# A change to a kernel

A Trainium2 kernel in raw Bass. Each change is traced through the code before it is run; then its result is given, and at the end why.

## The inputs

From the reference program:

~~~python
D_MODEL = 1024
BATCH = 1
SEQ = 512
DEPTH = 1
PLE_DIM = 256
D_FF = 2816
N_HEADS = 8
N_KV_HEADS = 2
HEAD_DIM = 64
HEADS_PER_GROUP = N_HEADS // N_KV_HEADS
NSA_WIDTH = N_HEADS * HEAD_DIM
KV_WIDTH = N_KV_HEADS * HEAD_DIM
S5_WIDTH = D_MODEL - NSA_WIDTH
S5_GROUP = 16
S5_GROUPS = S5_WIDTH // S5_GROUP
S5_STATE = 64
CMP_LEN = 32
CMP_STRIDE = 16
CMP_HIDDEN = 256
SEL_BLOCK = 64
SEL_TOPK = 16
WINDOW = 512
Q_BLOCK = 128
ROPE_THETA = 10000.0
RMS_EPS = 1e-6
NEG = -1e30
BIG = 1e9
IN_COLS = NSA_WIDTH + 6 * KV_WIDTH + 3 * N_HEADS + S5_WIDTH
DEPTH_2 = 2
D_RG = D_MODEL
RG_HEADS = 8
RG_HEAD_DIM = D_RG // RG_HEADS
D_ML = D_MODEL
ML_HEADS = 4
ML_HEAD_DIM = D_ML // ML_HEADS
D_MIX = D_RG + D_ML
D_IN = 2 * D_RG + 3 * D_ML
CONV_WIDTH = 4
RG_C = 8.0
ML_CHUNK = 128
EPS = 1e-6
_drawn_inputs = setup_inputs
def setup_inputs(seed=0):
    out = dict(first_inputs(seed))
    for name, value in second_inputs(seed + 1).items():
        if name != "x":
            out[name + "_2"] = value
    return out
def setup_inputs(seed=0):
    import zlib
    import numpy as np
    out = dict(_drawn_inputs(seed))
    spreads = {}
    factors = {'norm_ffn1': 2.755,
     'norm_mix': 3.773,
     'cmp_pe_k': 8.0,
     'cmp_pe_v': 3.057,
     's5_a_re': 64.0,
     's5_a_im': 2.874,
     's5_log_dt': 2.899,
     's5_b_re': 4.05,
     's5_b_im': 4.067,
     's5_c_re': 4.102,
     's5_c_im': 4.021,
     's5_b_glu': 8.0,
     'norm_ffn2': 3.112,
     'norm_ple': 6.803,
     'norm_g_2': 8.0,
     'rg_conv_b_2': 5.302,
     'rg_w_a_2': 2.871,
     'rg_b_a_2': 23.766,
     'rg_b_x_2': 8.0,
     'ml_conv_b_2': 8.0,
     'ml_w_if_2': 8.0,
     'ml_norm_g_2': 8.0,
     'final_g_2': 8.15}
    for name, (base, spread) in spreads.items():
        noise = np.random.default_rng([zlib.crc32(name.encode()), seed]).standard_normal(out[name].shape)
        drawn = base * np.exp(spread * noise) if base else spread * noise
        out[name] = jnp.asarray(drawn.astype(out[name].dtype))
    for name, factor in factors.items():
        out[name] = (out[name] * factor).astype(out[name].dtype)
    return out
~~~

## The kernel

This version passes the check below. Parts that the changes do not touch are left out, as marked.

~~~python
import itertools
from contextlib import ExitStack
import numpy as np
import concourse.bass as bass
from concourse import mybir
ALU = mybir.AluOpType
ACT = mybir.ActivationFunctionType
F32 = mybir.dt.float32
F32R = mybir.dt.float32r
AXX = mybir.AxisListType.X
P = 128
T = 512
# ... lines 13 to 42 left out
def plan():
# ... lines 44 to 58 left out
    for c, tiles in enumerate((range(3), range(3, 8))):
        out.append(("w_ple", c, 1024, True))
        out.extend(("w_pg", m, 1024, True) for m in tiles)
    for l in range(2):
        for part in (0, 2, 1):
            out.extend(("w_in2", 40 * l + 8 * part + m, 1024, True) for m in range(8))
# ... lines 65 to 67 left out
        out.extend(("w_in2", 40 * l + 8 * part + m, 1024, True) for part in (3, 4) for m in range(8))
# ... lines 69 to 71 left out
    def __init__(self, sem, step=1):
        self.sem, self.step, self.n, self.value, self.dry = sem, step, 0, {}, True
    def up(self, *name):
        self.n += self.step
        self.value[name] = self.n
        return self.sem, self.step
    def at(self, *name):
        if not name:
            return self.sem, max(self.value.values(), default=self.step)
        if self.dry:
            return self.sem, self.value.get(name, self.step)
        return self.sem, self.value[name]
# ... lines 84 to 88 left out
    def then_inc(self, sem, n):
        return self
# ... lines 91 to 93 left out
    def wait_ge(self, sem, value):
        if value > self.seen.get(sem.name, 0):
            self.seen[sem.name] = value
            if self.e is not None:
                self.e.wait_ge(sem, value)
# ... lines 99 to 133 left out
M_, A_, S_ = ALU.mult, ALU.add, ALU.subtract
FFNS = {"a": ("n1", "mix"), "b": ("n2", "ple")}
OUT2 = out2_order()
def s5_order():
    for b in range(-1, 9):
# ... lines 139 to 144 left out
            yield "drive", b + 1, 0
            yield "drive", b + 1, 1
        if 0 <= b < 8:
            yield ("rest",)
# ... lines 149 to 154 stand in the diff
        return itertools.islice(s5, n)
    for m in range(4):
        yield "u", m
    yield ("rt",)
    yield from some(2)
    for i in range(8):
# ... lines 161 to 166 stand in the diff
        if i == 3:
            yield "positions", 0
            yield "pairs", 1
        if i in (3, 4):
            yield "turn", i - 1
        if i > 5:
            yield "turn", i - 2
        if i >= 4:
            yield "squeeze", 0, i - 4
        yield from some(3)
    yield "positions", 1
# ... lines 178 to 183 stand in the diff
        if z == 0:
            yield "compressed", 0
    yield ("gates",)
    work = [(i, kind, qt) for i in range(4) for kind in (1, 2) for qt in range(4)]
    closing = []
    for n in range(34):
        if closing:
            yield ("values", *closing.pop(0))
        if n > 1:
# ... lines 193 to 196 left out
            if qt == 3:
                closing += [(i, kind, part) for part in range(2)]
# ... lines 199 to 204 left out
        if n == 4:
            yield "compressed", 1
        if 1 < n < 9:
            yield "weigh", n - 2
# ... lines 209 to 231 left out
def program(nc, D, out):
    ctx = ExitStack()
    with ctx:
        def sem(name):
            return ctx.enter_context(nc.semaphore(name))
        at = [0]
# ... lines 238 to 247 left out
        TMP = tiles_(sb("TMP", 4 * T))
# ... lines 249 to 286 left out
        COS, SIN, IDENT, ONES, ROT = (const(n) for n in ("cos", "sin", "ident", "ones", "rot"))
# ... lines 288 to 291 left out
        def ar(at, *shape):
            n = int(np.prod(shape))
            assert at + n <= NAR, (at, shape)
            v = AR[:, at:at + n]
            if len(shape) == 2:
                v = v.rearrange("p (a b) -> p a b", b=shape[1])
            if len(shape) == 3:
                v = v.rearrange("p (a b c) -> p a b c", b=shape[1], c=shape[2])
            return v
        P_, A, V, G = Sig(sem("s_pe_done")), Sig(sem("s_act_done")), Sig(sem("s_dve_done")), Sig(sem("s_pool_done"))
# ... lines 302 to 305 left out
        X = {}
        def loaded(name):
            if name not in X:
                X[name] = Sig(sem("s_" + name), 16)
# ... lines 310 to 316 stand in the diff
        place_of = {}
        nth = 0
        for k, (name, i, n, split) in enumerate(order):
            place_of[name, i] = (k, nth if split else None, n)
            nth += split
        splits = [(name, i) for name, i, n, split in order if split]
        def split_order():
# ... lines 324 to 326 left out
            for used in range(1, len(order) + 1):
                done += order[used - 1][3]
                ready = []
                while nxt < len(splits) and place_of[splits[nxt]][0] < used + NSLOT and nxt < done + NW:
                    ready.append(splits[nxt])
# ... lines 332 to 348 left out
        ring = []
        def take(pe, *name):
            b, sig, by = ring.pop(0)
            if sig is not None:
                pe.wait_ge(*sig.at(*by))
            bank_of[name] = b
            return PS[b], b
        def give(b, sig, *by):
            ring.append((b, sig, by))
        def bank(*name):
            return PS[bank_of.get(name, 0)]
# ... lines 360 to 379 left out
            return SMALL[:, 16 * i:16 * i + 16]
        V_ = [ar(10240 + 1024 * i, 2, T) for i in range(2)]
        XAp = ar(12288, 2, T)
        XBp = ar(19456, 16, 2, 31)
        CEf = ar(12288, 1024)
        CE = CEf.rearrange("p (a b c) -> p a b c", b=8, c=32)
        CEa = CEf.rearrange("p (a c) -> p a c", c=32)[:, :, 0:31]
        Q = ar(13312, 4, T)
        KC, KSL, KW, VCT = (AR[:, 15360 + T * i:15360 + T * (i + 1)] for i in range(4))
        ROPE_TO = (KC, VCT, KSL, KW, Q[:, 0, :], Q[:, 1, :], Q[:, 2, :], Q[:, 3, :])
        VT = ar(17408, 4, 256)
        GT, GX = ar(18432, 4, 24), ar(18528, 4, 24)
        CM, CS = ar(18624, 32), ar(18656, 32)
        HIDc = ar(18688, 2, 64)
# ... lines 394 to 399 stand in the diff
        E1, E3 = ar(19040, 2, 4).rearrange("p a (z j) -> p a z j", j=2), ar(19056, 2, 2)
        HALF_B = ar(20512, 4)
        TURN = ar(20448, 4, 16).rearrange("p (a z) t -> p a z t", z=2)
        RT = ar(19064, 4)
        WK2, WV2 = ar(19072, 2, 128), ar(19328, 2, 64)
        PTb = [HX[:, 2048 * i:2048 * i + 2048].rearrange("p (k t) -> p k t", t=T) for i in range(3)] + [TMP]
        PB = HX[:, 6144:8192].rearrange("p (a t) -> p a t", t=T)
        PTC = [KC, VCT]
# ... lines 408 to 439 left out
        OG = [TMP[:, 0, :], TMP[:, 1, :], SQ[:, 0, :], SQ[:, 1, :], RS, RR, TMP[:, 2, :], TMP[:, 3, :]]
# ... lines 441 to 451 left out
        def head_em(h):
            return TMP[:, 2 + h % 2, :]
# ... lines 454 to 474 left out
        def pe_program(e):
            pe = PE(e)
            ring[:] = [(b, None, ()) for b in range(7)]
            def mm(o, l, r, start, stop):
                return pe.matmul(o, l, r, start=start, stop=stop, skip_group_check=True)
# ... lines 480 to 493 left out
            def tile(name, i, xh, xl, ready):
                ps, b = take(pe, name, i)
# ... lines 496 to 499 left out
            def colsum(st):
                pe.wait_ge(*G.at("sq", st, 7))
                pe.wait_ge(*loaded("consts").at())
# ... lines 503 to 505 left out
            def s5_weights():
                for z, src in enumerate((ATr, ATi)):
                    ps, b = take(pe, "s5_a", z)
                    pe.wait_ge(*V.at("s5_at"))
                    for y4 in range(4):
                        t = pe.transpose(ps[:, P * y4:P * y4 + P], src[:, 4 * y4:4 * y4 + 4, :].rearrange("p a b -> p (a b)"), IDENT)
                    t.then_inc(*P_.up("s5_a", z))
                    give(b, V, "s5_a", z)
                ps, b = take(pe, "s5_thru")
# ... lines 515 to 546 left out
            def w_out(m, ks, first, last):
                hi, lo = rows(hi_of("w_out", m), P), rows(lo_of("w_out", m), P)
                o = w_out_banks[m][0][:, :]
                for k in ks:
                    pe.wait_ge(*HI.at("w_out", m))
                    pe.wait_ge(*A.at("part", k))
# ... lines 553 to 555 left out
                for k in ks:
                    pe.wait_ge(*V.at("part", k))
# ... lines 558 to 561 left out
            for step, *at_ in mix_order():
                if step == "u":
                    give(w_in(at_[0]), V, "u", at_[0])
                elif step == "rt":
                    ps, b = take(pe, "rt")
                    pe.wait_ge(*V.at("rs", "mix"))
                    for j in range(4):
                        t = pe.transpose(ps[:, P * j:P * j + P], RS[:, P * j:P * j + P], IDENT)
# ... lines 570 to 572 left out
                elif step == "drive":
                    b, j = at_
                    y4 = b // 2
                    if j == 0:
                        bs = [take(pe, "drive", 2 * b + x) for x in range(2)]
# ... lines 578 to 580 left out
                        for half, (even, odd) in enumerate(((SAr, SBr), (SAi, SBi))):
                            for e, w in enumerate((even, odd)):
                                for x, (ps, _) in enumerate(bs):
                                    r = slice(32 * (2 * (b % 2) + x), 32 * (2 * (b % 2) + x) + 32)
# ... lines 585 to 588 left out
                elif step == "read":
                    b, = at_
                    y4, r = b // 2, slice(64 * (b % 2), 64 * (b % 2) + 64)
                    ps, bY = take(pe, "read", b)
                    pe.wait_ge(*V.at("s5_thru", 3))
                    mm(ps[slice(64 - r.start, 128 - r.start), 0:HT], THRU[r, y4, r], U[r, y4, 0:HT], True, False)
# ... lines 595 to 615 left out
                                    t = mm(o[:, 1:HT], w[:, t16, :], x[:, 0:HT - 1], False, z == 3)
                    t.then_inc(*P_.up("read", b))
                    give(bY, V, "read", b)
                elif step == "qk":
# ... lines 620 to 631 stand in the diff
                        hc_banks[z] = [take(pe, "squeeze", z, mt) for mt in range(2)]
                    name = ("wk1", "wv1")[z]
                    w = rows(raw_of(name, c), 256)
                    pe.wait_ge(*raw_in(name, c))
                    pe.wait_ge(*V.at("positions", z))
                    for mt in range(2):
                        for i in range(4):
                            ii = 4 * c + i
                            t = mm(hc_banks[z][mt][0][:, 0:62], w[:, i, P * mt:P * mt + P],
                                   XBp[:, ii, :, :].rearrange("p g c -> p (g c)"), ii == 0, ii == 15)
                    t.then_inc(*P_.up(name, c))
                    if c == 3:
                        for mt in range(2):
                            give(hc_banks[z][mt][1], A, "hidc", z, mt)
                elif step == "compressed":
                    z, = at_
                    ps, b = take(pe, "compressed", z)
                    pe.wait_ge(*A.at("hidc", z, 1))
                    pe.wait_ge(*loaded("small_w").at())
                    if z == 0:
                        for mt in range(2):
                            t = mm(ps[:, 0:62], WK2[:, mt, :], HIDc[:, mt, 0:62], mt == 0, mt == 1)
                    else:
                        for g in range(2):
                            for mt in range(2):
                                t = mm(ps[0:31, 64 * g:64 * g + 64], HIDc[:, mt, 31 * g:31 * g + 31], WV2[:, mt, :], mt == 0, mt == 1)
                    t.then_inc(*P_.up("compressed", z))
                    give(b, A, "compressed", z)
                elif step == "v":
                    z, tt = at_
                    if (z, tt) == (0, 0):
                        for j in range(4):
                            v_banks[j] = take(pe, "v", j)
# ... lines 665 to 679 left out
                elif step == "weigh" and at_[0] < 4:
                    qt, = at_
                    bs = [take(pe, "weigh", qt, hf) for hf in range(2)]
                    pe.wait_ge(*G.at("turn", 7))
                    pe.wait_ge(*A.at("compressed", 0))
                    ts = {}
                    for i in range(4):
                        for hf, (ps, b) in enumerate(bs):
                            r = slice(64 * hf, 64 * hf + 64)
                            ts[hf] = mm(ps[:, 32 * i:32 * i + 31], Q[r, i, P * qt:P * qt + P], KCC[r, 31 * hf:31 * hf + 31], True, True)
                    for hf, (ps, b) in enumerate(bs):
                        ts[hf].then_inc(*P_.up("weigh", qt, hf))
                        give(b, V, "weigh", qt, hf)
                elif step == "scores":
# ... lines 694 to 696 left out
                    bs = [take(pe, "scores", i, kind, qt, hf) for hf in range(2)]
                    pe.wait_ge(*G.at("turn", 3))
                    pe.wait_ge(*G.at("turn", 4 + i))
                    for hf in range(2):
                        r = slice(64 * hf, 64 * hf + 64)
# ... lines 702 to 706 left out
                elif step == "flip":
                    i, kind, qt = at_
                    for hf in range(2):
                        ps, b = take(pe, "flip", i, kind, qt, hf)
                        u = (2 * (8 * i + 4 * (kind - 1) + qt) + hf) % 4
                        pe.wait_ge(*A.at("exp", i, kind, qt, hf))
                        for kb in range(qt + 1):
                            t = pe.transpose(ps[:, P * kb:P * kb + P], PB[:, u, P * kb:P * kb + P], IDENT)
                        t.then_inc(*P_.up("flip", i, kind, qt, hf))
                        give(b, V if i == 3 and hf else A, "flip", i, kind, qt, hf)
                elif step == "values":
                    i, kind, part = at_
                    n = 2 * (kind % 2)
                    if part == 0:
                        ps, b = take(pe, "shares", i, kind)
                        pe.wait_ge(*V.at("share", i, kind))
                        for qt in range(4):
                            for hf in range(2):
                                t = mm(ps[64 * hf:64 * hf + 64, P * qt:P * qt + P],
                                       SHARE[:, kind - 1, qt, hf:hf + 1].to_broadcast([P, 64]), IDENT, True, True)
                        t.then_inc(*P_.up("shares", i, kind))
                        give(b, A, "shares", i, kind)
                        out_bank[i, kind] = take(pe, "values", i, kind)
                    if part == 0 and kind == 2:
                        for hf in range(2):
                            ps, b = take(pe, "ptc", i, hf)
                            pe.wait_ge(*V.at("weigh", 6))
                            for qt in range(4):
                                t = pe.transpose(ps[0:31, P * qt:P * qt + P], CE[:, qt, 2 * i + hf, 0:31], IDENT)
                            t.then_inc(*P_.up("ptc", i, hf))
                            give(b, A, "ptc", i, hf)
                    if part == 1 and kind == 2:
                        ps, b = take(pe, "cmp", i)
                        pe.wait_ge(*A.at("compressed", 1))
                        for hf in range(2):
                            pe.wait_ge(*A.at("ptc", i, hf))
                            t = mm(ps[64 * hf:64 * hf + 64, :], VC[0:31, 64 * hf:64 * hf + 64], PTC[hf][0:31, :], True, True)
                        t.then_inc(*P_.up("cmp", i))
                        give(b, V, "with_cmp", i)
                    pe.wait_ge(*A.at("flip", i, kind, 3, 0))
                    pe.wait_ge(*(V if i == 3 else A).at("flip", i, kind, 3, 1))
                    pe.wait_ge(*A.at("vt", 3))
                    for kb in (2 * part, 2 * part + 1):
# ... lines 750 to 753 left out
                    t.then_inc(*P_.up("values", i, kind, part))
                    if part == 1:
                        give(out_bank[i, kind][1], V, "gated", i, kind)
                elif step == "glu":
                    m, = at_
                    ps, b = take(pe, "w_glu", m)
# ... lines 760 to 762 left out
                    for k in range(4):
                        t = mm(ps[:, :], w[:, k, :], U[:, k, :], k == 0, k == 3)
                    t.then_inc(*P_.up("w_glu", m))
# ... lines 766 to 771 stand in the diff
                    w_out(at_[0], (0, 1, 2), False, False)
            P_.name("mixed")
            P_.name("end", "mix")
            stat_free = next(r for r in ring if r[0] == 7)[1:]
            ring[:] = [r for r in ring if r[0] != 7]
            for m in range(KD):
                if m < 3:
                    w_out(m, (3,), False, True)
                else:
                    w_out_banks[m] = take(pe, "w_out", m)
# ... lines 782 to 785 left out
            for m in range(KD):
                if m in (0, 3):
                    c = m // 3
                    hi, lo = rows(hi_of("w_ple", c), T), rows(lo_of("w_ple", c), T)
                    for j in range(4):
                        w = slice(P * j, P * j + P)
                        ple_banks[4 * c + j] = ps, b = take(pe, "ple", 4 * c + j)
# ... lines 793 to 808 left out
            def square_sum(name, early, last, early_done, last_done):
                ps, b = take(pe, "square_sum", name)
# ... lines 811 to 818 left out
            def spread(name, at_):
                ps, b = take(pe, "spread", name)
                pe.wait_ge(*V.at("rstd", name))
                for j in range(4):
                    t = mm(ps[:, P * j:P * j + P], TOK[:, at_ + j:at_ + j + 1].to_broadcast([P, P]), IDENT, True, True)
# ... lines 824 to 829 left out
            square_sum("final", ACC2, TMP[:, 3, :], G.at("sq2", 6), A.at("sq2", 7))
            give(spread("final", 4), V, "scaled", 0, 7)
            give(spread("l0", 0), A, "rs_copy", 0)
            for l in range(2):
# ... lines 834 to 837 left out
                def proj(part, m):
                    return tile("w_in2", 40 * l + 8 * part + m, HNHk, HNLk, hn(st))
                def gates(hh):
                    for z in range(2):
                        ps, b = take(pe, "rg_gate", l, z, hh)
                        pe.wait_ge(*V.at("conv", l, hh))
                        pe.wait_ge(*loaded("rg_w").at(l))
# ... lines 845 to 847 left out
                bs = [take(pe, *c) for c in first]
# ... lines 849 to 873 left out
                for c in range(2):
                    for h in (2 * c, 2 * c + 1):
                        for z in range(2):
                            name = ("ml_wqk", 4 * l + 2 * z + c)
                            hi, lo = rows(hi_of(*name), 256), rows(lo_of(*name), 256)
                            for mt in range(2):
# ... lines 880 to 913 left out
                for c in range(2):
# ... lines 915 to 917 left out
                    pe.wait_ge(*loaded("w_if").at(l))
# ... lines 919 to 1018 left out
        def act_program(e):
            act = ACTe(e)
            todo = split_order()
            def hi_next(n=1):
                for name, i in itertools.chain(*itertools.islice(todo, n)):
# ... lines 1024 to 1027 left out
                    act.activation(hi_of(name, i), raw_of(name, i), ACT.Copy).then_inc(*HI.up(name, i))
            def load_x(k):
                act.dma_start(H[:, k:k + 1, :], D["xT"][:, k:k + 1, :]).then_inc(*loaded(f"x{k}").up())
            load_x(0)
            act.dma_start(VEC[:, :], D["vecs"]).then_inc(*loaded("vecs").up())
# ... lines 1033 to 1035 left out
            def h_of(st, k):
                return loaded(f"x{k}").at() if st == "n1" else V.at("h", st, k)
# ... lines 1038 to 1046 left out
            def post(st, gain, k):
                act.wait_ge(*h_of(st, k))
                act.wait_ge(*loaded("vecs").at())
                act.activation(HNH[:, k, :], H[:, k, :], ACT.Copy, scale=vec(gain, k)).then_inc(*A.up("hn", st, k))
# ... lines 1051 to 1059 left out
            def s5_params():
                dt, x, th, k, r, cs, sn, t1 = (sm(i) for i in range(8))
                act.wait_ge(*loaded("vecs").at())
# ... lines 1063 to 1073 left out
            def side(z, half, i):
# ... lines 1075 to 1083 left out
                elif (half, i) == (0, 1):
                    act.wait_ge(*loaded("c").at())
                    act.activation(STMP[:, 0:1024], CB, ACT.Silu).then_inc(*A.up("c_silu"))
            def ffn(z):
                st, nxt = FFNS[z]
                for half in range(2):
                    for mi in range(11):
# ... lines 1091 to 1095 left out
                        act.activation(TMP[:, q, :], TMP[:, q, :], ACT.Silu).then_inc(*A.up("silu", z, half, mi))
# ... lines 1097 to 1099 left out
                        act.activation(HIDH[:, mi, :], TMP[:, q, :], ACT.Copy).then_inc(*A.up("hid", z, half, mi))
# ... lines 1101 to 1113 left out
            act.dma_start(AR[:, 19072:19456], D["small_w"]).then_inc(*loaded("small_w").up())
            for step, *at_ in mix_order():
# ... lines 1116 to 1119 left out
                elif step == "rt":
                    act.wait_ge(*P_.at("rt"))
                    act.activation(RT, bank("rt")[:, :].rearrange("p (j x) -> p j x", j=4)[:, :, 0], ACT.Copy).then_inc(*A.up("rt"))
                    act.activation(MASK[:, 0:P], IDENT, ACT.Copy)
# ... lines 1124 to 1129 stand in the diff
                    act.wait_ge(*(G.at("turn", 0) if z == 0 else V.at("vct")))
                    if z:
                        act.wait_ge(*V.at("positions", 0))
                    for g in range(2):
                        act.dma_start(XAp[0:64, g, :], src[64 * g:64 * g + 64, :]).then_inc(*loaded("pairs").up())
                        act.dma_start(XAp[64:128, g, 0:T - 1], src[64 * g:64 * g + 64, 1:T]).then_inc(*loaded("pairs").up(z))
                elif step == "squeeze":
                    z, c = at_
                    hi_next()
                    for mt in range(2 if c == 3 else 0):
                        act.wait_ge(*P_.at(("wk1", "wv1")[z], 3))
                        if z:
                            act.wait_ge(*P_.at("compressed", 0))
                        act.activation(HIDc[:, mt, 0:62], bank("squeeze", z, mt)[:, 0:62], ACT.Gelu_apprx_tanh).then_inc(*A.up("hidc", z, mt))
                elif step == "compressed":
                    z, = at_
                    act.wait_ge(*P_.at("compressed", z))
                    if z == 0:
                        act.activation(KCC[:, 0:62], bank("compressed", 0)[:, 0:62], ACT.Copy).then_inc(*A.up("compressed", 0))
                    else:
                        act.activation(VC[0:31, :], bank("compressed", 1)[0:31, 0:128], ACT.Copy).then_inc(*A.up("compressed", 1))
                elif step == "v":
                    z, tt = at_
                    if z:
                        act.wait_ge(*P_.at("v", 1, tt))
                        act.wait_ge(*A.at("rt"))
                        ps = bank("v", tt)
                        act.activation(VT[:, tt, :], ps[:, 0:256], ACT.Copy, scale=RT[:, tt:tt + 1]).then_inc(*A.up("vt", tt))
                        act.activation(GX[:, tt, :], ps[:, 256:280], ACT.Copy, scale=RT[:, tt:tt + 1]).then_inc(*A.up("gx", tt))
# ... lines 1159 to 1163 left out
                elif step == "weigh" and at_[0] == 4:
                    act.wait_ge(*V.at("weigh", 4))
                    act.activation(CEa, CEa, ACT.Exp).then_inc(*A.up("weigh"))
# ... lines 1167 to 1174 left out
                elif step == "flip":
                    i, kind, qt = at_
                    n = 2 * (kind % 2)
                    for hf in range(1 if i == 3 else 2):
# ... lines 1179 to 1181 left out
                        act.activation(PTb[n + hf][:, 0:qt + 1, P * qt:P * qt + P],
                                       bank("flip", i, kind, qt, hf)[:, 0:P * (qt + 1)].rearrange("p (k t) -> p k t", t=P),
                                       ACT.Copy).then_inc(*A.up("flip", i, kind, qt, hf))
                elif step == "values":
                    i, kind, part = at_
                    if part == 0:
                        act.wait_ge(*P_.at("shares", i, kind))
                        act.activation(SHARES[kind - 1], bank("shares", i, kind)[:, :], ACT.Copy).then_inc(*A.up("shares", i, kind))
                        for hf in range(2 if kind == 2 else 0):
                            act.wait_ge(*P_.at("ptc", i, hf))
                            if i:
                                act.wait_ge(*P_.at("cmp", i - 1))
                            act.activation(PTC[hf][0:31, :], bank("ptc", i, hf)[0:31, :], ACT.Copy).then_inc(*A.up("ptc", i, hf))
                    elif i == 3 and kind == 2:
                        act.wait_ge(*V.at("o", 3))
                        act.activation(OH[:, 3, :], Q[:, 3, :], ACT.Copy).then_inc(*A.up("part", 3))
                elif step == "gelu":
                    for m in range(4):
                        act.wait_ge(*V.at("read", 2 * m + 1))
# ... lines 1201 to 1207 left out
                elif step == "s5_out":
                    m, = at_
                    act.wait_ge(*V.at("s5_out", m))
                    act.activation(pairs_of(OH[:, 4 + m, :]), in_order(U[:, m, :]), ACT.Copy, scale=0.5).then_inc(*A.up("part", 4 + m))
                elif step == "o_part":
# ... lines 1213 to 1215 left out
                    act.activation(OH[:, i, :], Q[:, i, :], ACT.Copy).then_inc(*A.up("part", i))
# ... lines 1217 to 1223 left out
            act.dma_start(PT_, D["pT"]).then_inc(*loaded("pT").up())
            for k in range(2):
                act.wait_ge(*loaded("pT").at())
                act.activation(PTH[:, k, :], PT_[:, k, :], ACT.Copy).then_inc(*A.up("pt", k))
            ffn("b")
            def ple_squares(m):
# ... lines 1230 to 1234 left out
                elif m == KD - 1:
# ... lines 1236 to 1238 left out
                    act.activation(TMP[:, 3, :], H[:, m, :], ACT.Square, scale=vec("norm_final", m)).then_inc(*A.up("sq2", m))
                else:
# ... lines 1241 to 1244 left out
                    act.activation(TMP[:, 2 + m % 2, :], H[:, m, :], ACT.Square, scale=vec("norm_final", m)).then_inc(*A.up("sq2", m))
            for m in range(KD):
# ... lines 1247 to 1252 left out
                act.activation(TMP[:, q, :], TMP[:, q, :], ACT.Sigmoid).then_inc(*A.up("ple", m))
# ... lines 1254 to 1262 left out
            def rs_copy(name, nth):
                act.wait_ge(*P_.at("spread", name))
                act.activation(RS, bank("spread", name)[:, :], ACT.Copy).then_inc(*A.up("rs_copy", nth))
            for l in range(2):
# ... lines 1267 to 1282 left out
                act.dma_start(AR[:, 2048:4096], D["rg_w"][l]).then_inc(*loaded("rg_w").up(l))
# ... lines 1284 to 1289 left out
                for hh in range(8):
# ... lines 1291 to 1296 left out
                    act.activation(XP[hh % 2][:, 3:515], bank("w_in2", 40 * l + hh)[:, :], ACT.Copy).then_inc(*A.up("xp", l, hh))
                    if hh > 2:
                        gates(hh - 3)
                for m in range(8):
# ... lines 1301 to 1305 left out
                    act.activation(XM[:, m, 3:515], bank("w_in2", 40 * l + 16 + m)[:, :], ACT.Copy).then_inc(*A.up("xm", l, m))
# ... lines 1307 to 1311 left out
                    act.activation(TMP[:, q, :], RX[:, m, :], ACT.Tanh, scale=ca).then_inc(*A.up("rg_tanh", l, m))
# ... lines 1313 to 1320 left out
                def xhi(m):
# ... lines 1322 to 1326 left out
                    act.activation(XHI[m], XC[:, m, :], ACT.Copy).then_inc(*A.up("xhi", l, m))
# ... lines 1328 to 1336 left out
                for h in range(4):
                    for z in range(2):
                        for mt in range(2):
# ... lines 1340 to 1342 left out
                            act.activation((Q2, K2)[z][:, m, :], bank("qk2", l, z, m)[:, :], ACT.Copy).then_inc(*A.up("qk2", l, z, m))
# ... lines 1344 to 1348 left out
                act.activation(GV, bank("gv", l)[:, 0:256].rearrange("p (a b) -> p a b", b=32), ACT.Copy).then_inc(*A.up("gv", l))
                def values(c):
                    for tt in range(4):
                        act.wait_ge(*P_.at("v2", l, tt, c))
                        act.wait_ge(*P_.at("qk2_done", l))
                        act.activation(V2[:, tt, T * c:T * c + T], bank("v2", l, tt, c)[:, :], ACT.Copy).then_inc(*A.up("v2", l, tt, c))
                if l == 0:
                    act.activation(ONE[:, :], ONES, ACT.Copy).then_inc(*A.up("one"))
# ... lines 1357 to 1377 left out
                act.activation(ET, bank("et", l)[:, :].rearrange("p (j h x) -> p j h x", j=4, h=4)[:, :, :, 0], ACT.Copy).then_inc(*A.up("et", l))
# ... lines 1379 to 1407 left out
                for m in range(8):
                    act.wait_ge(*G.at("rg_y", l, m))
                    act.wait_ge(*P_.at("cells", l))
                    act.activation(YRH[:, m, :], Y[:, m, :], ACT.Copy).then_inc(*A.up("yh", l, m))
# ... lines 1412 to 1422 left out
                for m in range(8):
                    act.wait_ge(*V.at("normed", l, m))
                    act.wait_ge(*P_.at("proj_done", l))
                    act.activation(HNH[:, m, :], Q2[:, m, :], ACT.Copy).then_inc(*A.up("yh", l, 8 + m))
# ... lines 1427 to 1440 left out
        def dve_program(e):
# ... lines 1442 to 1466 left out
            def s5_params():
# ... lines 1468 to 1519 left out
                dve.wait_ge(*loaded("s5_bc").at())
# ... lines 1521 to 1615 left out
            def ffn(z):
                st, nxt = FFNS[z]
                for half in range(2):
                    for mi in range(11):
# ... lines 1620 to 1626 left out
                        dve.tensor_tensor(TMP[:, q, :], bank("w13" + z, i)[:, :], RS, M_).then_inc(*V.up("gate", z, half, mi))
                        dve.wait_ge(*A.at("silu", z, half, mi))
                        dve.wait_ge(*P_.at("w13" + z, i + 1))
                        dve.tensor_tensor(TMP[:, q, :], TMP[:, q, :], bank("w13" + z, i + 1)[:, :], M_).then_inc(*V.up("prod", z, half, mi))
                        dve.wait_ge(*A.at("hid", z, half, mi))
                        dve.tensor_tensor(HIDL[:, mi, :], TMP[:, q, :], f32(HIDH[:, mi, :]), S_).then_inc(*V.up("hid", z, half, mi))
                        side(z, half, mi)
                    for m in range(KD):
# ... lines 1635 to 1637 left out
                        dve.tensor_tensor(TMP[:, 3, :], bank("w2" + z, half * 8 + m)[:, :], RS, M_).then_inc(*V.up("down", z, half, m))
                        mine()
                        stt(H[:, m, :], TMP[:, 3, :], 0.5, H[:, m, :], M_, A_).then_inc(*V.up("h", nxt if half else "half" + z, m))
# ... lines 1641 to 1649 left out
            for step, *at_ in mix_order():
# ... lines 1651 to 1701 left out
                elif step == "read":
                    b, = at_
                    y4, r = b // 2, slice(64 * (b % 2), 64 * (b % 2) + 64)
                    d_at = VEC_AT["s5_d"][0]
                    dve.wait_ge(*P_.at("read", b))
                    for e, src in ((1, r), (0, slice(64 - r.start, 128 - r.start))):
                        u = U[r, y4, HT * e:HT * e + HT]
                        stt(u, u, VEC[r, d_at + y4:d_at + y4 + 1], bank("read", b)[src, 0:HT], M_, A_).then_inc(*V.up("read", b))
                elif step == "qk":
# ... lines 1711 to 1715 left out
                    else:
                        if i >= 4 and i != 5:
                            dve.wait_ge(*G.at("turn", i - 4))
# ... lines 1719 to 1727 stand in the diff
                    if z:
                        dve.wait_ge(*P_.at("wk1", 3))
                    for g in range(2):
# ... lines 1731 to 1738 left out
                elif step == "weigh":
                    part, = at_
                    if part < 4:
                        ce = CE[:, part, :, :].rearrange("p (i f) c -> p f i c", f=2)
                        cneg = const("cneg").rearrange("p (q c) -> p q c", c=32)
                        dve.wait_ge(*V.at("positions", 1))
                        for hf in range(2):
                            dve.wait_ge(*P_.at("weigh", part, hf))
                            v = bank("weigh", part, hf)[:, 0:128].rearrange("p (h c) -> p h c", c=32)[:, :, 0:31]
                            dve.tensor_tensor(ce[:, hf, :, 0:31], v, bc(cneg[:, part, 0:31], 1, [P, 4, 31]), A_).then_inc(*V.up("weigh", part, hf))
                    elif part == 4:
# ... lines 1750 to 1752 left out
                        dve.tensor_tensor(CEa, CEa, bc(CM, 2, [P, 32, 31]), S_).then_inc(*V.up("weigh", 4))
                    elif part == 5:
                        dve.wait_ge(*A.at("weigh"))
# ... lines 1756 to 1760 left out
                    else:
# ... lines 1762 to 1769 left out
                        dve.tensor_tensor(CEa, CEa, bc(CS, 2, [P, 32, 31]), M_).then_inc(*V.up("weigh", 6))
# ... lines 1771 to 1800 left out
                elif step == "low":
                    k, = at_
                    dve.wait_ge(*A.at("part", k))
                    if k < 4:
                        dve.tensor_tensor(OL[:, k, :], Q[:, k, :], f32(OH[:, k, :]), S_).then_inc(*V.up("part", k))
                    else:
                        mine()
                        stt(pairs_of(OL[:, k, :]), in_order(U[:, k - 4, :]), 0.5, pairs_of(f32(OH[:, k, :])), M_, S_).then_inc(*V.up("part", k))
                elif step == "values" and at_[2] == 1:
                    i, kind, part = at_
# ... lines 1811 to 1816 left out
                    else:
                        dve.wait_ge(*P_.at("cmp", i))
                        mine()
                        dve.tensor_tensor(GATED, bank("cmp", i)[:, :], GATED, A_).then_inc(*V.up("with_cmp", i))
# ... lines 1821 to 1824 left out
                        if i == 3:
                            dve.wait_ge(*A.at("part", 3))
                            dve.tensor_tensor(OL[:, 3, :], Q[:, 3, :], f32(OH[:, 3, :]), S_).then_inc(*V.up("part", 3))
# ... lines 1828 to 1838 left out
            for m in range(KD):
# ... lines 1840 to 1847 left out
                dve.tensor_tensor(TMP[:, q, :], bank("w_pg", m)[:, :], RS, M_).then_inc(*V.up("ple_in", m))
                dve.wait_ge(*A.at("ple", m))
                dve.wait_ge(*P_.at("ple", m))
                dve.tensor_tensor(TMP[:, q, :], bank("ple", m)[:, :], TMP[:, q, :], M_).then_inc(*V.up("ple_out", m))
                mine()
                dve.tensor_tensor(H[:, m, :], H[:, m, :], TMP[:, q, :], A_).then_inc(*V.up("h", "l0", m))
# ... lines 1854 to 1881 left out
            for l in range(2):
# ... lines 1883 to 1922 left out
                for m in range(8):
                    lo_next()
                    dve.wait_ge(*A.at("rg_sq", l, m))
                    stt(CX[:, m, :], CX[:, m, :], 1.0, TMP[:, m % 4, :], A_, M_).then_inc(*V.up("rg_u", l, m))
# ... lines 1927 to 2041 left out
        def pool_program(e):
# ... lines 2043 to 2045 left out
            for k in range(4, KD):
                pool.wait_ge(*loaded(f"x{k}").at())
            pool.dma_start(CONST[:, :], D["consts"]).then_inc(*loaded("consts").up())
            pool.dma_start(AR[:, 4096:5120], D["s5_bc"][:, 0:1024]).then_inc(*loaded("s5_bc").up())
            pool.dma_start(AR[:, 0:2048], D["s5_bc"][:, 1024:3072]).then_inc(*loaded("s5_bc").up())
# ... lines 2051 to 2068 left out
            for step, *at_ in mix_order():
# ... lines 2070 to 2090 left out
                elif step == "rope":
                    i, = at_
                    pool.wait_ge(*V.at("rope", i))
                    pool.wait_ge(*loaded("consts").at())
                    pool.tensor_tensor(ROPE_TO[i], TMP[:, i % 4, :], COS, M_).then_inc(*G.up("rope", i))
                elif step == "turn":
                    i, = at_
                    dst = ROPE_TO[i]
                    pool.wait_ge(*V.at("turn", i))
                    mine()
                    pool.tensor_tensor(dst, dst, TMP[:, i % 4, :], A_).then_inc(*G.up("turn", i))
# ... lines 2102 to 2107 left out
            pool.dma_start(CB, D["c"].partition_broadcast(P)).then_inc(*loaded("c").up())
# ... lines 2109 to 2111 left out
            for m in range(1, KD - 1):
# ... lines 2113 to 2115 left out
                pool.tensor_tensor(ACC2, ACC2, TMP[:, 2 + m % 2, :], A_).then_inc(*G.up("sq2", m))
            for l in range(2):
# ... lines 2118 to 2124 left out
                pool.dma_start(RSf[:, 0:768], D["w_if"][l]).then_inc(*loaded("w_if").up(l))
# ... lines 2126 to 2180 left out
        def sp_program(e):
            sp = SPe(e)
            for k, (name, i, n, split) in enumerate(order):
# ... lines 2184 to 2187 left out
                if k == 0:
                    for x in range(1, KD, 2):
                        sp.dma_start(H[:, x:x + 1, :], D["xT"][:, x:x + 1, :]).then_inc(*loaded(f"x{x}").up())
# ... lines 2191 to 2233 left out
def _layout(I):
    f = np.float32
    A = {}
# ... lines 2237 to 2246 left out
    part = lambda k: w[:, 512 + 128 * k:640 + 128 * k]
# ... lines 2248 to 2256 left out
        A[n] = np.concatenate([_tiles(a[512 * k:512 * k + 512], 256) for k in range(4)], 0)
# ... lines 2258 to 2296 left out
    V = {
        "norm_ffn1": _cols(I["norm_ffn1"][0]), "norm_mix": _cols(I["norm_mix"][0]), "norm_ffn2": _cols(I["norm_ffn2"][0]),
        "norm_ple": _cols(I["norm_ple"][0]), "norm_final": _cols(I["norm_final"]),
        "a_re": _cols(I["s5_a_re"][0]), "a_im": _cols(I["s5_a_im"][0]), "log_dt": _cols(np.repeat(I["s5_log_dt"][0], 64)),
        "s5_d": _cols(I["s5_d"][0]), "b_glu": _cols(I["s5_b_glu"][0]), "pe_k": _cols(I["cmp_pe_k"][0]), "pe_v": _cols(I["cmp_pe_v"][0]),
        "norm_g": two(I["norm_g_2"]), "b_ada": two(I["b_ada_2"]),
# ... lines 2303 to 2313 left out
    I = {k: np.asarray(v) for k, v in inputs.items()}
# ... lines 2315 to 2324 left out
~~~

## The check

Each version is built for the chip and then run in the instruction-level simulator with its race detector on. The run must end, and the outputs must be finite and agree with the reference within bounds. A version can fail by a data race, a semaphore race, a deadlock, NaN or inf, wrong values, a read of memory that it has not written, or a refusal by the build. The simulator fills memory that was never written with NaN and refuses most reads of bytes that still belong to an earlier tile.

## Change 1, to the kernel above

~~~diff
--- before.py
+++ after.py
@@ -149,6 +149,7 @@
             yield "back", b, 0
             yield "back", b, 1
 ROPED = ("kc", "vc", "ksl", "kw", "q0", "q1", "q2", "q3")
+TURNS = (0, 2, 3, 4, 5, 6, 7)
 def mix_order():
     s5 = s5_order()
     def some(n):
@@ -161,6 +162,8 @@
         yield "qk", i
         if i != 1:
             yield "rope", i
+        if i and i != 2:
+            yield "swap", i - 1
         if i == 1:
             yield "turn", 0
             yield "pairs", 0
@@ -178,6 +181,8 @@
     for z in range(2):
         for tt in range(4):
             yield "v", z, tt
+            if (z, tt) == (0, 0):
+                yield "swap", 7
             if z == 0 and tt < 2:
                 yield "turn", 6 + tt
             yield from some(1)
@@ -310,7 +315,7 @@
             return X[name]
         for k in range(KD):
             loaded(f"x{k}")
-        for name in ("vecs", "consts", "s5_bc", "small_w", "pairs", "pT", "c", "rg_w", "w_if"):
+        for name in ("vecs", "consts", "s5_bc", "small_w", "pairs", "pT", "c", "rg_w", "w_if", "turned0", "turned1"):
             loaded(name)
         SIGS = [P_, A, V, G, HI, LO, *X.values()]
         order = plan()
@@ -394,6 +399,7 @@
         KCC = ar(18816, 64)
         VC = ar(18880, 128)
         NEG_MAX = ar(19008, 2, 2)
+        TURNED = [ar(17408 + T * i, T) for i in range(2)]
         SUMS, SHARE = (ar(20648 + 16 * i, 2, 8).rearrange("p a (q f) -> p a q f", f=2) for i in range(2))
         GATED = ar(19456, T)
         SHARES = [COS, SIN]
@@ -620,12 +626,6 @@
                     i, = at_
                     b = w_in(4 + i)
                     give(b, V, *(("vct",) if i == 1 else ("rope", i)))
-                elif step == "turn":
-                    i, = at_
-                    ps, b = take(pe, "turn", i)
-                    pe.wait_ge(*V.at("rope", i))
-                    mm(ps[:, :], ROT, TMP[:, i % 4, :], True, True).then_inc(*P_.up("turn", i))
-                    give(b, V, "turn", i)
                 elif step == "squeeze":
                     z, c = at_
                     if c == 0:
@@ -766,6 +766,8 @@
                     give(b, A, "glu", m)
                 elif step == "out_s5":
                     for m in range(3):
+                        if ring[0][0] == 7:
+                            ring.append(ring.pop(0))
                         w_out_banks[m] = take(pe, "w_out", m)
                         w_out(m, (4, 5, 6, 7), True, False)
                 elif step == "out_first":
@@ -1124,6 +1126,15 @@
                     act.activation(MASK[:, P:2 * P], const("causal"), ACT.Copy).then_inc(*A.up("mask"))
                 elif step == "qk":
                     hi_next()
+                elif step == "swap":
+                    i, = at_
+                    n = TURNS.index(i)
+                    act.wait_ge(*V.at("rope", i))
+                    if n > 1:
+                        act.wait_ge(*V.at("turn", TURNS[n - 2]))
+                    for r in range(4):
+                        act.dma_start(TURNED[n % 2][32 * r:32 * r + 32, :],
+                                      TMP[32 * (r ^ 1):32 * (r ^ 1) + 32, i % 4, :]).then_inc(*loaded(f"turned{n % 2}").up(i))
                 elif step == "pairs":
                     z, = at_
                     src = (KC, VCT)[z]
@@ -1719,9 +1730,10 @@
                         stt(TMP[:, i % 4, :], bank("w_inA", 4 + i)[:, :], 0.125 if i > 3 else 1.0, RS, M_, M_).then_inc(*V.up("rope", i))
                 elif step == "turn":
                     i, = at_
-                    dve.wait_ge(*P_.at("turn", i))
+                    n = TURNS.index(i)
+                    dve.wait_ge(*loaded(f"turned{n % 2}").at(i))
                     dve.wait_ge(*G.at("rope", i))
-                    dve.tensor_tensor(TMP[:, i % 4, :], bank("turn", i)[:, :], SIN, M_).then_inc(*V.up("turn", i))
+                    dve.tensor_tensor(TMP[:, i % 4, :], TURNED[n % 2], SIN, M_).then_inc(*V.up("turn", i))
                 elif step == "positions":
                     z, = at_
                     dve.wait_ge(*loaded("pairs").at(z))
~~~

### Trace

1. The diff, hunk by hunk.
 - `TURNS` maps turn index to n: 0→0, 2→1, 3→2, 4→3, 5→4, 6→5, 7→6.
 - `mix_order` gains `swap` steps: i=1 yields swap 0, i=3..7 yield swaps 2..6, and v(0,0) yields swap 7.
 - The semaphores `turned0` and `turned1` are added.
 - `TURNED` is two [128, 512] views at AR 17408 and 17920.
 - PE loses its `turn` branch: one bank take, a wait on V `rope`, the ROT matmul and one give.
 - `out_s5` moves bank 7 to the back of the ring when it is at the front.
 - ACT gains four DMAs per swap.
 - The DVE `turn` waits on `turned` and reads `TURNED` in place of PSUM.

2. Step order. At i=1: rope would be skipped, swap 0, turn 0. At i=3: swap 2, turn 2. At i=4: swap 3, turn 3. At i=5: swap 4. At i=6: swap 5, turn 4. At i=7: swap 6, turn 5. At v(0,0): swap 7, turn 6. At v(0,1): turn 7. Every swap precedes its turn.

3. Can ACT and DVE lock each other? Swap n>1 waits on V `turn` of `TURNS[n - 2]`: swap 3 on turn 0, swap 4 on turn 2, swap 5 on turn 3, swap 6 on turn 4, swap 7 on turn 5. Each of those turns stands earlier in the order. The `rope` wait of swap i-1 also names an earlier step, issued after ACT's own `hi_next()` for qk i. No cycle appears in these lines.

4. Semaphore values. Each swap adds 4 × 16 = 64, and `up(i)` overwrites `value[(i,)]`, so `at(i)` is the count after the fourth DMA. `turned0` gives 64, 128, 192, 256 for turns 0, 3, 5, 7; `turned1` gives 64, 128, 192 for 2, 4, 6. The Trainium skill's DMA page warns that two batches in flight on one semaphore can fill each other's count. Here batch n+2 is issued only after V `turn` n, and that turn first waits for batch n in full. Partial fills therefore cannot satisfy a wait early.

5. TMP hazards. The DMA reads TMP[i%4] after V `rope` i. DVE overwrites that slot in `turn` i only after the full DMA count and `G.at("rope", i)`. The next rope on the slot, at i+4, waits on `G.at("turn", i - 4)`, which follows V `turn`. For i=5 the earlier i=1 has no rope or turn. These orders hold.

6. Operands. Source and destination are [32, 512] SBUF blocks, starting on partitions 0, 32, 64 and 96, with partitions in dim 0 and fp32 on both sides, as far as the printed names show. A plain ACT-issued copy fits. `tensor_tensor(TMP, TURNED, SIN)` has two SBUF inputs, both starting at partition 0, so the quadrants agree.

7. Does the swap equal the ROT product? With HEAD_DIM 64, exchanging 32-partition halves inside each 64 rows gives the permutation. Whether the minus sign sits in `rot` or in `sin` is in left-out layout lines, and the diff changes neither. That remains open; a signed ROT would give wrong values.

8. Ring. Seven takes disappear. Each remaining take gets the oldest release, and with fewer takes a release is further in the past, so no later dependence arises from the count. At the end `next(r for r in ring if r[0] == 7)` needs bank 7 in the ring. The three held banks of `out_s5` avoid it: if 7 leads it goes to the back, and another entry is taken. The glu and values takes are given back. This hunk serves the shifted rotation.

9. Removed waits. PE no longer waits on V `rope` and DVE no longer on `P_` `turn`. The consumers of roped data wait by name on Pool: `G.at("turn", 7)`, `G.at("turn", 3)`, `G.at("turn", 4 + i)` and `G.at("turn", 0)`. Any left-out line that relied on the old order cannot be judged.

10. Who else owns AR 17408 to 18431? `VT = ar(17408, 4, 256)` covers exactly those 1024 columns. VT tt=0,1 lie on TURNED[0]; tt=2,3 lie on TURNED[1]. The last reads are turn 6 (n=5, TURNED[1]) and turn 7 (n=6, TURNED[0]), both by DVE. Earlier owners of the range before swap 0 are in left-out lines.

11. Is the first VT write ordered after turn 7? ACT at v(1,0) runs `act.wait_ge(*P_.at("v", 1, tt))`, `act.wait_ge(*A.at("rt"))`, then writes VT[:, 0, :], columns 17408 to 17663. The last V wait ACT has printed before that is in swap 7, on V `turn` 5. Turn 7 itself waits on swap 7's DMA completion and `G.at("rope", 7)`, so it can run late.

12. Could PE carry the order? After v(0,1), PE runs three s5 steps, `compressed` 0 and v(1,0). `compressed` waits on `A.at("hidc", 0, 1)` and `small_w`, neither from DVE. Its bank comes from releases made before the four v banks were taken or soon after, and none printed names V `turn` 7; the old give on V `turn` 7 was removed. V is one in-order counter, so any later V wait by PE would close it: a `LO` wait for the second v weight or a `read` step could do this. The v body and the s5 details are left out, so neither can be credited. Before the change VT had no such reader, so no wait was needed.

13. Pool adds nothing: `G.at("turn", 7)` is first waited on by PE in `weigh` 0, which comes after VT is written.

14. Weighing. Semaphores, TMP reuse, operands and the ring close. The riskiest access is ACT's VT write over TURNED[0] while DVE turn 7 may still read it; no printed wait orders them, and only a left-out wait, such as one by PE on a later DVE step, could. The ROT sign is a lesser unknown. The forecast is a data race on that range, held with moderate confidence.

Verdict before the run: it fails with a data race (chance of passing: 45 in 100).

### Result

The version failed with a data race.

~~~text
RaceCondition: Single-core race (core 0)
WRITE(AR_63) without proper synchronization with prior op READ(AR_63) which is DVE instruction #416, but this WRITE is only synchronized with DVE instructions through #400.
Prior Instruction I-3874 : DVE TensorTensor wait:S[s_pool_done]>=50 out=[dt.float32@TMP_50_set+1536:[[2048, 128], [1, 512]]] in=[dt.float32@AR_63_set+17408:[[20800, 128], [1, 512]], dt.float32@CONST_56_set+512:[[2048, 128], [1, 512]]] op=AluOpType.mult  update:S[s_dve_done]++1
Current Instruction I-1126 : ACT Activation wait:S[s_act_done]>=86 out=[dt.float32@AR_63_set+17408:[[20800, 128], [1, 256]]] in=[dt.float32@PS4_set:[[512, 128], [1, 256]], 0, dt.float32@AR_63_set+19064:[[20800, 128], [1, 1]], 0] func=ActivationFunctionType.Copy  update:S[s_act_done]++1
~~~

## Trying a fix

Step 11 found it: ACT I-1126 writes VT tile 0 at AR 17408, 256 columns, over TURNED[0], which DVE #416 (I-3874), the last turn, still reads; ACT knows DVE only through #400. ACT must wait on V `turn` 7 before VT, which also covers turn 6 on TURNED[1].

~~~diff
--- before.py
+++ after.py
@@ -1164,4 +1164,5 @@
                     if z:
                         act.wait_ge(*P_.at("v", 1, tt))
+                        act.wait_ge(*V.at("turn", 7))
                         act.wait_ge(*A.at("rt"))
                         ps = bank("v", tt)
~~~

DVE finishes turns 6 and 7 before ACT writes any VT tile, so both halves of the shared range are ordered. Turn 7 needs swap 7, which ACT issues earlier, and Pool `rope` 7, so no printed cycle appears. The remaining risks are a signed ROT, whose minus the copy would lose, and a left-out line that relied on the removed PE waits. Neither shows in the message, and both weigh less than the cure. Chance of passing: 82 in 100.

The patched version passed the check.

The run confirms that one ACT wait on V `turn` 7 clears the race and that no deadlock follows; the patched version was not run on a chip. The patch cures the fault and keeps the whole change, giving up the overlap of ACT's first `VT` copy with turn 7. The bank 7 hunk in `out_s5` was never tested alone, so its need is not proven.

## Why change 1 failed

The rule comes from the message: a write must be synchronised with the prior read of the same bytes. Before the change no turn read `VT`'s columns: each took its operand from `bank("turn", i)`, which `give(b, V, "turn", i)` protected. The Trainium skill's architecture page calls unsynchronised concurrent access a real hazard: on a chip turn 7 could multiply V values into q3 (not run).

The trace in hindsight. Steps 10 and 11 decided it: the overlap, and ACT's v(1,0) writing after a last printed V wait that names only turn 5. The message puts the order at DVE #400, short of turn 7's read at #416; it does not say which step #400 is.

Step 9 overstates one point: of PE's V `rope` waits only the explicit one in the `turn` branch went, since `give(b, V, *(("vct",) if i == 1 else ("rope", i)))` still makes the next taker of that bank wait on V `rope`. Step 12's list of PE work after v(0,1) leaves out v(0,2) and v(0,3). Neither bears on the verdict.

Step 12 could not credit a PE wait in the left-out v body and s5 details. The first result settles that no such wait reached turn 7. Its remark on where `compressed` got its bank was a guess.

Step 7 left the sign of ROT open. The patched version exchanges the halves by plain copies and its values agree within the bounds, so the exchange serves in place of the `ROT` product. The message does not name the columns from 17920 on, turn 6 against `VT` tt=2 and 3. Turn 6 comes before turn 7 on DVE, so the added wait orders them too.

To carry over. When a change places a scratch buffer on columns that another tensor takes over later, find the last reads of the scratch and check that each write of the new owner to those bytes is ordered after them. A wait in the writer, or a chain of waits through another engine, may give that order, but it must cover the last read and not merely an earlier use of the same slot.
